# A change to a kernel

A Trainium2 kernel in raw Bass. Each change is traced through the code before it is run; then its result is given, and at the end why.

## The inputs

From the reference program:

~~~python
D_MODEL = 1024
BATCH = 1
SEQ = 2048
DEPTH = 1
SSM_WIDTH = D_MODEL // 2
SSM_GROUP = 16
SSM_GROUPS = SSM_WIDTH // SSM_GROUP
SSM_STATE = 64
SB_HEAD_DIM = 64
SB_WIDTH = D_MODEL // 2
SB_HEADS = SB_WIDTH // SB_HEAD_DIM
MIX_WIDTH = SSM_WIDTH + SB_WIDTH
IN_WIDTH = SSM_WIDTH + 3 * SB_WIDTH
Q_BLOCK = 128
MEM_LEN = 256
XA_HEADS = 4
XA_HEAD_DIM = 128
XA_WIDTH = XA_HEADS * XA_HEAD_DIM
D_FF = 4 * D_MODEL
NORM_EPS = 1e-6
DT_MIN = 1e-3
DT_MAX = 1e-1
kernel_name = "hymba_s5_stickbreaking_block"
_drawn_inputs = setup_inputs
def setup_inputs(seed: int = 0) -> dict:
    key = jax.random.key(seed)
    ks = jax.random.split(key, 32)
    def nrm(k, shape, scale):
        return jax.random.normal(k, shape, jnp.float32) * scale
    def gain(k, shape):
        return 1.0 + 0.01 * jax.random.normal(k, shape, jnp.float32)
    L = DEPTH
    n = jnp.arange(SSM_STATE, dtype=jnp.float32)
    return {
        "x": nrm(ks[0], (BATCH, SEQ, D_MODEL), 1.0),
        "mem": nrm(ks[1], (BATCH, MEM_LEN, D_MODEL), 1.0),
        "g_mix": gain(ks[2], (L, D_MODEL)),
        "w_in": nrm(ks[3], (L, D_MODEL, IN_WIDTH), D_MODEL ** -0.5),
        "ssm_a_re": -0.5 + 0.01 * jax.random.normal(ks[4], (L, SSM_GROUPS, SSM_STATE), jnp.float32),
        "ssm_a_im": jnp.pi * n + 0.01 * jax.random.normal(ks[5], (L, SSM_GROUPS, SSM_STATE), jnp.float32),
        "ssm_log_dt": jax.random.uniform(ks[6], (L, SSM_GROUPS), jnp.float32, math.log(DT_MIN), math.log(DT_MAX)),
        "ssm_b_re": nrm(ks[7], (L, SSM_GROUPS, SSM_STATE, SSM_GROUP), (2 * SSM_GROUP) ** -0.5),
        "ssm_b_im": nrm(ks[8], (L, SSM_GROUPS, SSM_STATE, SSM_GROUP), (2 * SSM_GROUP) ** -0.5),
        "ssm_c_re": nrm(ks[9], (L, SSM_GROUPS, SSM_GROUP, SSM_STATE), 0.5),
        "ssm_c_im": nrm(ks[10], (L, SSM_GROUPS, SSM_GROUP, SSM_STATE), 0.5),
        "ssm_d": nrm(ks[11], (L, SSM_WIDTH), 1.0),
        "ssm_w_glu": nrm(ks[12], (L, SSM_WIDTH, SSM_WIDTH), SSM_WIDTH ** -0.5),
        "sb_g_q": gain(ks[13], (L, SB_HEAD_DIM)),
        "sb_g_k": gain(ks[14], (L, SB_HEAD_DIM)),
        "g_out_ssm": gain(ks[15], (L, SSM_WIDTH)),
        "g_out_sb": gain(ks[16], (L, SB_WIDTH)),
        "w_out": nrm(ks[17], (L, MIX_WIDTH, D_MODEL), MIX_WIDTH ** -0.5),
        "g_xa": gain(ks[18], (L, D_MODEL)),
        "g_mem": gain(ks[19], (L, D_MODEL)),
        "xa_w_q": nrm(ks[20], (L, D_MODEL, XA_WIDTH), D_MODEL ** -0.5),
        "xa_w_kv": nrm(ks[21], (L, D_MODEL, 2 * XA_WIDTH), D_MODEL ** -0.5),
        "xa_g_q": gain(ks[22], (L, XA_HEAD_DIM)),
        "xa_g_k": gain(ks[23], (L, XA_HEAD_DIM)),
        "xa_w_o": nrm(ks[24], (L, XA_WIDTH, D_MODEL), XA_WIDTH ** -0.5),
        "g_mlp": gain(ks[25], (L, D_MODEL)),
        "w_up": nrm(ks[26], (L, D_MODEL, D_FF), D_MODEL ** -0.5),
        "w_down": nrm(ks[27], (L, D_FF, D_MODEL), D_FF ** -0.5),
    }
def setup_inputs(seed=0):
    import zlib
    import numpy as np
    out = dict(_drawn_inputs(seed))
    spreads = {}
    factors = {'g_mix': 6.438,
     'ssm_a_re': 8.0,
     'sb_g_q': 8.0,
     'sb_g_k': 8.0,
     'g_out_ssm': 8.0,
     'g_out_sb': 8.0,
     'g_xa': 8.0,
     'g_mem': 8.0,
     'xa_g_q': 8.0,
     'xa_g_k': 8.0,
     'g_mlp': 7.411}
    for name, (base, spread) in spreads.items():
        noise = np.random.default_rng([zlib.crc32(name.encode()), seed]).standard_normal(out[name].shape)
        drawn = base * np.exp(spread * noise) if base else spread * noise
        out[name] = __import__('jax').numpy.asarray(drawn.astype(out[name].dtype))
    for name, factor in factors.items():
        out[name] = (out[name] * factor).astype(out[name].dtype)
    return out
~~~

## The kernel

This version passes the check below. Parts that the changes do not touch are left out, as marked.

~~~python
import math
from contextlib import ExitStack, contextmanager
from concourse import mybir
F32 = mybir.dt.float32
F32R = mybir.dt.float32r
BF16 = mybir.dt.bfloat16
I32 = mybir.dt.int32
ALU = mybir.AluOpType
ACT = mybir.ActivationFunctionType
AX_X = mybir.AxisListType.X
P = 128
BANK = 512
# ... lines 13 to 510 left out
                prev, cc = n - 4, c
                if prev < 0:
                    prev, cc = prev + 10, c - 1
                if prev < 4:
                    pe.wait_ge(qk_normed.sem, qk_normed.at(cc, prev + 1))
                else:
                    pe.wait_ge(copied.sem, copied.at(cc, prev - 3))
            def rows_product(c, b, n):
                j, kind = n % 2, n // 2
                await_bank(c, n)
                pe.wait_ge(w_split, 4 * (kind + 1))
                cols = slice(SSM_WIDTH * (kind + 1), SSM_WIDTH * (kind + 2))
                rows = slice(j * P, (j + 1) * P)
                out = acc[ACC(b, n)][:, :]
                for k in range(KC):
                    pe.matmul(out, ht_hi[b][:, k, rows], w_hi[:, k, cols], start=(k == 0), stop=False)
                    pe.matmul(out, ht_hi[b][:, k, rows], w_lo[:, k, cols], start=False, stop=False)
                    mm = pe.matmul(out, ht_lo[b][:, k, rows], w_hi[:, k, cols], start=False, stop=(k == KC - 1))
                mm.then_inc(product.sem, 1)
            def feature_product(c, b, f):
                await_bank(c, 6 + f)
                pe.wait_ge(w_split, W_PIECES)
                cols = slice(f * P, (f + 1) * P)
                out = acc[ACC(b, 6 + f)][:, 0:ROWS]
                for k in range(KC):
                    pe.matmul(out, w_hi[:, k, cols], ht_hi[b][:, k, :], start=(k == 0), stop=False)
                    pe.matmul(out, w_hi[:, k, cols], ht_lo[b][:, k, :], start=False, stop=False)
                    mm = pe.matmul(out, w_lo[:, k, cols], ht_hi[b][:, k, :], start=False, stop=(k == KC - 1))
                mm.then_inc(product.sem, 1)
            turn_h(0, 0)
            turn_h(0, 1)
            def body(c, b, more):
                pe.wait_ge(h_hi.sem, h_hi.at(c, 2))
                pe.wait_ge(h_lo.sem, h_lo.at(c, 2))
                if not more:
                    pe.wait_ge(scan.params_in, scan.LOADS * DMA)
                    for part in range(2):
                        pe.transpose(th_ps[:, 0, part * SSM_GROUPS:(part + 1) * SSM_GROUPS],
                                     scan.a_rows[:, part, :, :].rearrange("g a p -> g (a p)"),
                                     ident[0:SSM_GROUPS, 0:SSM_GROUPS]).then_inc(lam_turned, 1)
                rows_product(c, b, 0)
                rows_product(c, b, 1)
                rows_product(c, b, 2)
                if more:
                    turn_h(c + 1, 0)
                rows_product(c, b, 3)
                turn_qk(c, 0)
                rows_product(c, b, 4)
                turn_qk(c, 1)
                rows_product(c, b, 5)
                if more:
                    turn_h(c + 1, 1)
                feature_product(c, b, 0)
                feature_product(c, b, 1)
                turn_qk(c, 2)
                feature_product(c, b, 2)
                turn_qk(c, 3)
                feature_product(c, b, 3)
            steps(pe, body)
def W_PIECE(n):
    part = (n // 4 + 1) % 4
    return 2 * (n % 4), slice(part * 512, (part + 1) * 512)
def ACC(parity, n):
    return (10 * parity + n) % 4
def attention_units():
    units = []
    for i in range(SEQ // P):
        tiles = i + 1
        parts = -(-tiles // 4)
        cuts = [tiles * n // parts * P for n in range(parts + 1)]
        for n in range(parts - 1, -1, -1):
            units.append((i, cuts[n], cuts[n + 1], n == parts - 1, n == 0))
    return units
def stick_breaking(nc, q_dram, k_dram, v_dram, yt_dram, ahead):
    BLOCKS = SEQ // P
    HALF = SEQ // 2
    STEPS = HEADS // 2
    SCALE = HEAD ** -0.5
    WIDE = 512
    UNITS = attention_units()
# ... lines 591 to 599 stand in the diff
        sem = ctx.enter_context(semaphores(nc, "a_"))
        q_hi, q_lo = [sb(f"q_{part}", [P, SEQ], F32R) for part in ("hi", "lo")]
        k_hi, k_lo = [[sb(f"k_{part}{r}", [P, HALF], F32R) for r in range(3)] for part in ("hi", "lo")]
        v = [[sb(f"v{a}{r}", [P, BLOCKS * HEAD // 2]) for r in range(3)] for a in range(2)]
        ident = sb("ident", [P, P])
        ident16 = sb("ident16", [P, P], BF16)
        never16 = sb("never16", [P, P], BF16)
        yt = sb("yt", [P, 4, BANK])
        on = [sb(f"on{b}", [P, WIDE]) for b in range(ONS)]
        left = [[sb(f"left{a}{b}", [P, SEQ + 1]) for b in range(2)] for a in range(2)]
        w = [sb(f"w{b}", [P, WIDE]) for b in range(WS)]
        wt = [sb(f"wt{b}", [P, WIDE // P, P]) for b in range(WTS)]
        one = sb("one", [P, 1])
        z_ps = [ctx.enter_context(nc.psum_tensor(f"a_ps_z{b}", [P, WIDE], F32)) for b in range(ZS)]
        wt_ps = [ctx.enter_context(nc.psum_tensor(f"a_ps_wt{b}", [P, BANK], F32)) for b in range(2)]
        y_ps = ctx.enter_context(nc.psum_tensor("a_ps_y", [P, BANK], F32))
        ahead_loaded = sem("ahead_loaded")
        constants = sem("constants")
        ones_ready = sem("ones_ready")
        q_loaded = [sem(f"q_loaded{h}") for h in range(2)]
        k_loaded = [sem(f"k_loaded{h}") for h in range(2)]
        v_loaded = [sem(f"v_loaded{h}") for h in range(2)]
        begin_loaded = [sem(f"begin_loaded{a}") for a in range(2)]
        y_stored = [sem(f"y_stored{part}") for part in range(4)]
        scored = sem("scored")
        sig_on = sem("sig_on")
        sig_off = sem("sig_off")
        scanned = sem("scanned")
        weighed = sem("weighed")
        turned = sem("turned")
        copied_a = sem("copied_a")
        copied_d = sem("copied_d")
        pairs_gathered = sem("pairs_gathered")
        y_copied = sem("y_copied")
        groups = [(m, t0, min(4, (s[4] - s[3]) // P - t0)) for m, s in enumerate(SLOTS)
                  for t0 in range(0, (s[4] - s[3]) // P, 4)]
        first_group = [next(i for i, g in enumerate(groups) if g[0] == m) for m in range(N)] + [len(groups)]
        by_act = [g % 3 != 2 for g in range(len(groups))]
        acts_before = [sum(by_act[:g]) for g in range(len(groups) + 1)]
        blocks_of = [s * BLOCKS + i for s, a, i, *_ in SLOTS]
        final_slot = [max(m for m in range(N) if blocks_of[m] == n) for n in range(STEPS * BLOCKS)]
        block = ctx.enter_context(nc.Block())
        def wait(eng, of, count):
            if count > 0:
                eng.wait_ge(of, count)
        def wait_gathered(eng, slots):
            wait(eng, pairs_gathered, (slots + 1) // 2)
        def wait_copied(eng, g):
            wait(eng, copied_a, acts_before[g + 1])
            wait(eng, copied_d, g + 1 - acts_before[g + 1])
        def load_q(eng, step, a, cols, done):
            for part, dst in enumerate((q_hi, q_lo)):
                eng.dma_start(dst[a * HEAD:(a + 1) * HEAD, cols].bitcast(F32),
                              q_dram[2 * step + a, part * HEAD:(part + 1) * HEAD, cols]).then_inc(done, DMA)
        def load_k(eng, step, a, r, to, cols, done):
            for part, dst in enumerate((k_hi[r], k_lo[r])):
                eng.dma_start(dst[a * HEAD:(a + 1) * HEAD, to].bitcast(F32),
                              k_dram[2 * step + a, part * HEAD:(part + 1) * HEAD, cols]).then_inc(done, DMA)
        def load_begin(eng, a, cols, done_q, done_k):
            load_q(eng, 0, a, cols, done_q)
            load_k(eng, 0, a, 0, cols, cols, done_k)
        @block.sync
        def _(sp):
            def load_half(s, half):
                cols = slice(half * HALF, (half + 1) * HALF)
                r = (2 * s + half) % 3
                if s > 0:
                    scores_of_q = final_slot[(s - 1) * BLOCKS + (BLOCKS // 2 - 1 if half == 0 else BLOCKS - 1)] + 1
                    wait(sp, scored, scores_of_q)
                for a in range(2):
                    load_q(sp, s, a, cols, q_loaded[half])
                step_out = s - 1 if half else s - 2
                wait(sp, scored, (step_out + 1) * PER_STEP)
                for a in range(2):
                    load_k(sp, s, a, r, slice(0, HALF), cols, k_loaded[half])
                wait_gathered(sp, (step_out + 1) * PER_STEP)
                for a in range(2):
                    h = 2 * s + a
                    sp.dma_start(v[a][r][:, :].rearrange("p (i d) -> p i d", d=HEAD),
                                 v_dram[cols, h * HEAD:(h + 1) * HEAD].rearrange("(i p) d -> p i d", p=P)).then_inc(v_loaded[half], DMA)
# ... lines 680 to 706 left out
        def _(pool):
# ... lines 708 to 714 left out
            for m, (s, a, i, k0, k1, first, last) in enumerate(SLOTS):
# ... lines 716 to 718 left out
                if m >= WS:
                    pool.wait_ge(turned, first_group[m - WS + 1])
                pool.tensor_tensor(w[m % WS][:, 0:k1 - k0], on[m % ONS][:, 0:k1 - k0],
                                   left[a][i % 2][:, at + k0 + 1:at + k1 + 1], ALU.mult).then_inc(weighed, 1)
        @block.scalar
        def _(act):
            load_begin(act, 1, slice(0, BANK), begin_loaded[1], begin_loaded[1])
            def sigmoids(m):
                s, a, i, k0, k1, first, last = SLOTS[m]
                z = z_ps[m % ZS][:, 0:k1 - k0]
                act.wait_ge(scored, m + 1)
                if m >= ONS:
                    act.wait_ge(weighed, m - ONS + 1)
                act.activation(on[m % ONS][:, 0:k1 - k0], z, ACT.Sigmoid, scale=SCALE).then_inc(sig_on, 1)
                act.activation(z, z, ACT.Sigmoid, scale=-SCALE).then_inc(sig_off, 1)
            def copies(m):
                for g in range(first_group[m], first_group[m + 1]):
                    if by_act[g]:
                        _, t0, n = groups[g]
                        act.wait_ge(turned, g + 1)
                        wait_gathered(act, m - WTS + 1)
                        act.activation(wt[m % WTS][:, t0:t0 + n, :], wt_ps[g % 2][:, 0:n * P].rearrange("p (t q) -> p t q", q=P),
                                       ACT.Copy).then_inc(copied_a, 1)
            for m in range(N + ACT_LAG):
                if m < N:
                    sigmoids(m)
                if m >= ACT_LAG:
                    copies(m - ACT_LAG)
        @block.vector
        def _(dve):
# ... lines 749 to 753 left out
            def scan(m):
# ... lines 755 to 761 left out
                dve.tensor_tensor_scan(left[a][i % 2][:, at + k0:at + k1][:, ::-1], z_ps[m % ZS][:, 0:k1 - k0][:, ::-1],
# ... lines 763 to 765 left out
            def copies(m):
                for g in range(first_group[m], first_group[m + 1]):
                    if not by_act[g]:
                        _, t0, n = groups[g]
                        dve.wait_ge(turned, g + 1)
                        wait_gathered(dve, m - WTS + 1)
                        dve.tensor_copy(wt[m % WTS][:, t0:t0 + n, :],
# ... lines 773 to 782 left out
            for m in range(N + Y_LAG):
                if m >= Y_LAG:
                    copy_y(m - Y_LAG)
                if DVE_LAG <= m < N + DVE_LAG:
                    copies(m - DVE_LAG)
# ... lines 788 to 790 left out
        def _(pe):
            pe.wait_ge(constants, 5)
            def score(m):
# ... lines 794 to 801 left out
                wait(pe, scanned, m + 1 - ZS + 1)
                rows = slice(i * P, (i + 1) * P)
                bank = [z_ps[(m + a) % ZS] for a in range(2)]
# ... lines 805 to 820 left out
            def turn(m):
                pe.wait_ge(weighed, m + 1)
                for g in range(first_group[m], first_group[m + 1]):
# ... lines 824 to 826 left out
                    for t in range(n):
                        mm = pe.transpose(wt_ps[g % 2][:, t * P:(t + 1) * P], w[m % WS][:, (t0 + t) * P:(t0 + t + 1) * P],
                                          ident[:, :])
                    mm.then_inc(turned, 1)
            def gather(m):
# ... lines 832 to 839 left out
                for t in range(tiles):
# ... lines 841 to 843 left out
                    for a in range(2):
                        mm = pe.matmul(y_ps[a * HEAD:(a + 1) * HEAD, i % 2 * P:(i % 2 + 1) * P], v[a][(2 * s + half) % 3][:, cols],
                                       wt[(m + a) % WTS][:, t, :], start=(first and t == 0), stop=(last and t == tiles - 1))
                mm.then_inc(pairs_gathered, 1)
            for m in range(0, LEAD, 2):
                score(m)
            for m in range(0, N + GATHER_LAG + 1, 2):
                if m + LEAD < N:
                    score(m + LEAD)
                if 0 <= m + 1 - TURN_LAG < N:
                    turn(m + 1 - TURN_LAG)
                if 0 <= m + 2 - TURN_LAG < N:
                    turn(m + 2 - TURN_LAG)
                done = m + 1 - GATHER_LAG
                if 0 <= done < N and done % BATCH == 0:
                    for n in range(done, done + BATCH, 2):
# ... lines 860 to 2004 left out
        def pipeline(eng, stage, lags, before, link=None, ahead={}):
# ... lines 2006 to 2944 left out
~~~

## The check

Each version is built for the chip and then run in the instruction-level simulator with its race detector on. The run must end, and the outputs must be finite and agree with the reference within bounds. A version can fail by a data race, a semaphore race, a deadlock, NaN or inf, wrong values, a read of memory that it has not written, or a refusal by the build. The simulator fills memory that was never written with NaN and refuses most reads of bytes that still belong to an earlier tile.

## Change 1, to the kernel above

~~~diff
--- before.py
+++ after.py
@@ -591,9 +591,9 @@
     SLOTS = [(s, a, *u) for s in range(STEPS) for u in UNITS for a in range(2)]
     N = len(SLOTS)
     PER_STEP = N // STEPS
-    ZS, ONS, WS, WTS = 5, 6, 8, 12
-    LEAD, TURN_LAG, ACT_LAG, DVE_LAG, GATHER_LAG, Y_LAG = 4, 4, 8, 6, 11, 11
-    BATCH = 4
+    ZS, ONS, WS, WTS = 5, 6, 8, 10
+    LEAD, TURN_LAG, ACT_LAG, DVE_LAG, GATHER_LAG, Y_LAG = 4, 4, 8, 6, 9, 9
+    BATCH = 2
     with ExitStack() as ctx:
         def sb(name, shape, dt=F32):
             return ctx.enter_context(nc.sbuf_tensor("a_" + name, shape, dt))
~~~

### Trace

1. The hunk, by line.
 - `WTS` 12→10: the ring `wt` of SBUF tiles, indices `% WTS`, and the waits `wait_gathered(..., m - WTS + 1)` on `pairs_gathered`.
 - `GATHER_LAG` 11→9: the PE iteration of `gather`, and its loop's end.
 - `Y_LAG` 11→9: the DVE iteration of `copy_y`, and its loop's end.
 - `BATCH` 4→2: gathers come one pair at a time.

2. Slots and groups. `attention_units` gives i=0..3 one part, i=4..7 two, i=8..11 three and i=12..15 four. Cuts differ by at most 4 tiles (i=4: 0,2,5), so each slot has exactly one group and g = m. There are 40 pairs, `PER_STEP` 80. `by_act` is false for g%3==2, so slots 2, 5, 8, ..., 26 are copied by DVE. Block i=7 ends at pair 11, slots 22 and 23.

3. The ring of 10. Is `wt[x%10]` overwritten before the gather of slot x-10? Both cover the old owner. SBUF shrinks. `wt[(m + a) % WTS]` with m even stays in the ring. This part closes on those waits.

4. Gather schedule. Before: `done = m - 10`, taken at multiples of 4, so slots 4j..4j+3 were gathered at PE iteration 4j+10. After: `done = m - 8`, every even value, `range(done, done + 2, 2)`, one pair. Slots 0,1 come at iteration 8; 22,23 at iteration 30. The last pair N-2 comes at m = N+6, inside `range(0, N + GATHER_LAG + 1, 2)`, which reaches N+8. No gather is lost.

5. Can ring waits stall the PE? At iteration m it turns slots m-3 and m-2. A copy of slot m-4 asks for gathers through m-13 with rounding, and earlier iterations have gathered through m-9. No cycle there. ACT reaches `copies(m-4)` at its iteration m+4, after `sigmoids(m+4)`; `scored` covers slots through m+5 and `weighed` must cover through m-2, which the turn needs too. ACT closes.

6. Does `copy_y` now stand in front of a DVE copy the PE needs? DVE iteration m runs, in printed order, `copy_y(m - Y_LAG)` and then `copies(m - DVE_LAG)`. With 9 and 6, slot n's y copy is at iteration n+9, just before `copies(n+3)`. The bodies of `copy_y` and the wait in `turn` are left out. A copy of a finished `y_ps` must nevertheless wait for the gather that finishes it, and a turn into `wt_ps[g % 2]` must wait until group g-2 has left that bank, for which `wait_copied` is defined; otherwise PE and DVE or ACT would share a bank, which the Trainium skill's PSUM page calls a collision.

7. Trip n=23 (i=7, odd block, last part). The PE gathers 22,23 at iteration 30, after `turn(27)` and `turn(28)`. `turn(28)` writes `wt_ps[0]`, last held by group 26. 26%3 = 2, so DVE copies it, at DVE iteration 26+6 = 32. `copy_y(23)` is at iteration 23+9 = 32, ahead of it, and waits for 12 pairs, the twelfth being the gather in PE iteration 30. PE waits on DVE's copy of 26; DVE waits on the PE's gather of 22,23. The two streams are in order, so neither moves.

8. Does this model also condemn the passing code? There slot 23 was gathered at PE iteration 4·5+10 = 30 too, behind the same `turn(28)`, but `copy_y(23)` was at DVE iteration 34, two after `copies(26)`. Free. If y were copied at every block, the old n=81 would gather at iteration 90 after `turn(88)`, needing group 86 (86%3=2) at DVE iteration 92, where `copy_y(81)` also stood: a hang. So the passing code presumably copies after odd blocks only, as the two halves `i % 2` of one `y_ps` bank suggest. Odd-block end slots are 3, 7, 15, 23, ..., all 4j+3, and old lag 11 served those.

9. Does the answer depend on that choice? Odd-block ends satisfying n%3==2: 23, 35, 47. If even blocks copy too, n=5 already qualifies (group 8). If `copy_y` acts on the a=0 slot, n=22 waits at DVE iteration 31 for PE iteration 30, before `copies(26)` at 32. Every variant closes a cycle.

10. Could earlier stalls come first? For n=3, group 6 is ACT's; n=7, group 10 ACT's; n=15, group 18 ACT's. These trips run. Scores at PE iteration 30 (34, 35) ask `scanned` 31, met at DVE iteration 30.

11. Weighing: ring, gather count and space hold. The shortened `Y_LAG` puts `copy_y` ahead of `copies(n+3)`, and slot 23 against group 26 gives a cycle on every schedule. The unprinted waits are the one reservation; the forecast is a hang of PE and DVE early in the first step.

Verdict before the run: it deadlocks (chance of passing: 8 in 100).

### Result

The version deadlocked.

~~~text
DeadlockException: Deadlock detected!
simulate(): machine quiescent with 12 timeline(s) still parked — deadlock:
  Core 0: PE waits for DVE, DVE waits for PE.
  The program has branches, so an instruction said to be still to come may never run.
  Core 0: PE is stuck at I-10019 (Matmult, kernel.py:828): a_copied_d (Sem136) is 8 and must be >= 9. DVE I-8182 (TensorCopy, kernel.py:772) would add 1, but comes 2 instructions after I-8179, where DVE is stuck; 97 more instructions would add to it.
  Core 0: DVE is stuck at I-8179 (TensorCopy, kernel.py:782): a_pairs_gathered (Sem137) is 11 and must be >= 12. PE I-10031 (Matmult, kernel.py:845) would add 1, but comes 11 instructions after I-10019, where PE is stuck; 148 more instructions would add to it.
  Core 0: PL is stuck at I-4974 (EventSemaphore, just before kernel.py:721): a_scanned (Sem132) is 32 and must be >= 33. DVE I-8186 (TensorScalarPtr, kernel.py:762) would add 1, but comes 4 instructions after I-8179, where DVE is stuck; 287 more instructions would add to it.
  Core 0: ACT is stuck at I-6319 (EventSemaphore, just before kernel.py:732): a_scored (Sem129) is 36 and must be >= 37. PE I-10045 (Matmult, kernel.py:819) would a
~~~

## Trying a fix

Step 7 found it: the PE's wait for `a_copied_d` 9 is `turn(28)` needing DVE's copy of group 26, and DVE's wait for `a_pairs_gathered` 12 is `copy_y(23)`, issued just before that copy. A repair can issue the copy first; swapping the calls keeps every new constant.

~~~diff
--- before.py
+++ after.py
@@ -782,8 +782,8 @@
                     dve.tensor_copy(yt[:, part, two], y_ps[:, 0:2 * P]).then_inc(y_copied, 1)
             for m in range(N + Y_LAG):
+                if DVE_LAG <= m < N + DVE_LAG:
+                    copies(m - DVE_LAG)
                 if m >= Y_LAG:
                     copy_y(m - Y_LAG)
-                if DVE_LAG <= m < N + DVE_LAG:
-                    copies(m - DVE_LAG)
                 if m < N:
                     scan(m)
~~~

For an odd end slot n, the PE gathers at iteration n+7, after `turn(n+5)`, which needs group n+3. DVE now copies that group at iteration n+9 before `copy_y(n)`; its own gather wait reaches only n-6. The scores there need scans through n+7, already issued. Slots 35 and 47 are served alike. Counts and space stay the same. The unprinted waits on `y_stored` and `y_copied` are the remaining risk, since the y copy still comes earlier than in the passing kernel. Chance of passing: 90 in 100.

The patched version passed the check.

The run confirms that with `copies` ahead of `copy_y` in each DVE iteration the program ends with correct values; the patched version was not run on a chip. This cures the fault, since the order of issue itself changes and no wait is added or loosened. Every constant of the change stays, `Y_LAG` 9 included. The try's remark on `y_stored` and `y_copied` rested on left-out lines. Its sentence that DVE copies group n+3 holds only where `n % 3` is 2; for the other odd end slots ACT copies that group.

## Why change 1 failed

Before the PE gathers the end slot n of an odd block, it needs the groups up to n+3 copied. Where `n % 3` is 2, group n+3 is DVE's and is copied at iteration n+9, so the y copy of slot n must come after `copies(n + 3)` on DVE. With `Y_LAG` 9 both stood in iteration n+9, the y copy first. Before the change the lag of 11 ensured it, whatever the order of the two calls.

The rule comes from the message and the code's order. The Trainium skill's tensor and PSUM pages give DVE a strict FIFO and matmuls in program order, so a chip would hang too (not run).

The trace in hindsight. Step 7 decided it, and the result matches it. Steps 6 and 7 rested on left-out lines, the waits in `copy_y` and before the transpose; the message supplies both. Step 8's inference that y is copied only after odd blocks was a guess, though step 9 showed that the verdict did not depend on it; the stop at the twelfth pair, with no earlier one at n=5, fits it. Step 9's list of 23, 35 and 47 covers the first step only: slot 83, for one, has the same residue. Step 10's early trips did run. The ring of 10 and the single-pair gather batch also stand in the patched version, as does the y lag of 9, which was a fault only together with the order of the two calls.

To carry over. When a lag of a software pipeline changes, find for each blocking consumer the iteration where its producer runs, and check that nothing the producer needs first sits behind that consumer on the same in-order engine, including the order of calls within one iteration and every residue of an engine split such as `g % 3`.
